# Rescheduling of gate projections, normalisation and merge-weight preparation in the plans of the last two attention units

A Trainium2 kernel in raw Bass, reviewed for correctness before it was run.

## The reference

~~~python
import math
import jax, jax.numpy as jnp
from jax import lax
import numpy as np
D_MODEL = 1024
BATCH = 1
SEQ = 1024
DEPTH = 1
DEC_BATCH = 1
DEC_SEQ = 64
PAST_LEN = 1024
CHUNK = 64
Q_BLOCK = 128
H_A = 8
DH_A = 64
H_B = 4
DH_B = 64
DV_B = 2 * DH_B
W_A = H_A * DH_A
W_B = H_B * DV_B
D_FF = 2816
CONV_W = 3
EPS = 1e-6
LAYER_IDX = 1
LAMBDA_INIT = 0.8 - 0.6 * math.exp(-0.3 * (LAYER_IDX - 1))
ALIBI_SLOPES = np.array([2.0 ** (-8.0 * (i + 1) / H_B) for i in range(H_B)], dtype=np.float32)
SPLIT_POINTS = [W_A, 2 * W_A, 3 * W_A, 3 * W_A + H_A,
                3 * W_A + H_A + W_B, 3 * W_A + H_A + 2 * W_B, 3 * W_A + H_A + 3 * W_B,
                3 * W_A + H_A + 3 * W_B + D_MODEL]
N_IN = 3 * W_A + H_A + 3 * W_B + 2 * D_MODEL
kernel_name = 'hybrid_fox_diff_convffn_stream_step'
def rms_norm(x, g):
    xf = x.astype(jnp.float32)
    y = xf * lax.rsqrt(jnp.mean(xf * xf, axis=-1, keepdims=True) + EPS)
    return (y * g.astype(jnp.float32)).astype(x.dtype)
def mixer_inputs(x, g_attn, w_in, b_f, qn_a, kn_a, qn_b, kn_b):
    B, T, _ = x.shape
    z = rms_norm(x, g_attn) @ w_in
    qa, ka, va, fa, qb, kb, vb, gate_a, gate_b = jnp.split(z, SPLIT_POINTS, axis=-1)
    qa = rms_norm(qa.reshape(B, T, H_A, DH_A), qn_a)
    ka = rms_norm(ka.reshape(B, T, H_A, DH_A), kn_a)
    va = va.reshape(B, T, H_A, DH_A)
    logf = jax.nn.log_sigmoid((fa + b_f).astype(jnp.float32))
    qb = rms_norm(qb.reshape(B, T, H_B, 2, DH_B), qn_b)
    kb = rms_norm(kb.reshape(B, T, H_B, 2, DH_B), kn_b)
    vb = vb.reshape(B, T, H_B, DV_B)
    return qa, ka, va, logf, qb, kb, vb, gate_a, gate_b
def fox_attend(q, cq, qpos, k, v, ck, kpos):
    s = jnp.einsum('bqhd,bshd->bhqs', q, k).astype(jnp.float32) * (DH_A ** -0.5)
    decay = jnp.swapaxes(cq, 1, 2)[..., :, None] - jnp.swapaxes(ck, 1, 2)[..., None, :]
    mask = kpos[None, :] <= qpos[:, None]
    s = jnp.where(mask, s + decay, -jnp.inf)
    p = jax.nn.softmax(s, axis=-1)
    return jnp.einsum('bhqs,bshd->bqhd', p.astype(v.dtype), v)
def diff_lambda(lq1, lk1, lq2, lk2):
    f32 = jnp.float32
    return (jnp.exp(jnp.sum(lq1.astype(f32) * lk1.astype(f32)))
            - jnp.exp(jnp.sum(lq2.astype(f32) * lk2.astype(f32))) + LAMBDA_INIT)
def diff_attend(q, qpos, k, v, kpos, lam):
    s = jnp.einsum('bqhmd,bshmd->bhmqs', q, k).astype(jnp.float32) * (DH_B ** -0.5)
    dist = jnp.abs(qpos[:, None] - kpos[None, :]).astype(jnp.float32)
    slopes = jnp.asarray(ALIBI_SLOPES)[:, None, None, None]
    mask = (kpos // CHUNK)[None, :] <= (qpos // CHUNK)[:, None]
    s = jnp.where(mask, s - slopes * dist, -jnp.inf)
    p = jax.nn.softmax(s, axis=-1)
    a = p[:, :, 0] - lam * p[:, :, 1]
    return jnp.einsum('bhqs,bshe->bqhe', a.astype(v.dtype), v)
def branch_merge(x, oa, ob, gate_a, gate_b, subln_b, w_oa, w_ob, w_out):
    B, T, _ = x.shape
    ob = rms_norm(ob, subln_b) * (1.0 - LAMBDA_INIT)
    ya = oa.reshape(B, T, W_A) @ w_oa
    yb = ob.reshape(B, T, W_B) @ w_ob
    m = jax.nn.sigmoid(gate_a) * ya + jax.nn.sigmoid(gate_b) * yb
    return x + m @ w_out
def conv_ffn(x, prev_u, g_ffn, w_up, conv_w, conv_b, w_down):
    T = x.shape[1]
    u = rms_norm(x, g_ffn) @ w_up
    up = jnp.concatenate([prev_u, u], axis=1)
    c = conv_w[0] * up[:, :T] + conv_w[1] * up[:, 1:T + 1] + conv_w[2] * up[:, 2:T + 2] + conv_b
    a, b = jnp.split(c, 2, axis=-1)
    out = (jax.nn.silu(a) * b) @ w_down
    return x + out, up[:, -(CONV_W - 1):]
def setup_inputs(seed: int = 0) -> dict:
    key = jax.random.key(seed)
    keys = jax.random.split(key, 28)
    def n(i, shape, scale):
        return scale * jax.random.normal(keys[i], shape, jnp.float32)
    return {
        'x_prompt': n(0, (BATCH, SEQ, D_MODEL), 1.0),
        'x_sample': n(1, (DEC_BATCH, DEC_SEQ, D_MODEL), 1.0),
        'cache_a_k': n(2, (DEC_BATCH, PAST_LEN, H_A, DH_A), 1.0),
        'cache_a_v': n(3, (DEC_BATCH, PAST_LEN, H_A, DH_A), 1.0),
        'cache_a_logf': jax.nn.log_sigmoid(2.0 + n(4, (DEC_BATCH, PAST_LEN, H_A), 1.0)),
        'cache_b_k': n(5, (DEC_BATCH, PAST_LEN, H_B, 2, DH_B), 1.0),
        'cache_b_v': n(6, (DEC_BATCH, PAST_LEN, H_B, DV_B), 1.0),
        'state_ffn_conv': n(7, (DEC_BATCH, CONV_W - 1, 2 * D_FF), 1.0),
        'g_attn': 1.0 + n(8, (D_MODEL,), 0.1),
        'w_in': n(9, (D_MODEL, N_IN), D_MODEL ** -0.5),
        'b_f': 2.0 + n(10, (H_A,), 0.5),
        'qn_a': 1.0 + n(11, (DH_A,), 0.1),
        'kn_a': 1.0 + n(12, (DH_A,), 0.1),
        'qn_b': 1.0 + n(13, (DH_B,), 0.1),
        'kn_b': 1.0 + n(14, (DH_B,), 0.1),
        'lambda_q1': n(15, (DH_B,), 0.1),
        'lambda_k1': n(16, (DH_B,), 0.1),
        'lambda_q2': n(17, (DH_B,), 0.1),
        'lambda_k2': n(18, (DH_B,), 0.1),
        'subln_b': 1.0 + n(19, (DV_B,), 0.1),
        'w_oa': n(20, (W_A, D_MODEL), W_A ** -0.5),
        'w_ob': n(21, (W_B, D_MODEL), W_B ** -0.5),
        'w_out': n(22, (D_MODEL, D_MODEL), D_MODEL ** -0.5),
        'g_ffn': 1.0 + n(23, (D_MODEL,), 0.1),
        'w_up': n(24, (D_MODEL, 2 * D_FF), D_MODEL ** -0.5),
        'conv_w': n(25, (CONV_W, 2 * D_FF), CONV_W ** -0.5),
        'conv_b': n(26, (2 * D_FF,), 0.01),
        'w_down': n(27, (D_FF, D_MODEL), D_FF ** -0.5),
    }
def reference(x_prompt, x_sample, cache_a_k, cache_a_v, cache_a_logf, cache_b_k, cache_b_v,
              state_ffn_conv, g_attn, w_in, b_f, qn_a, kn_a, qn_b, kn_b,
              lambda_q1, lambda_k1, lambda_q2, lambda_k2, subln_b, w_oa, w_ob, w_out,
              g_ffn, w_up, conv_w, conv_b, w_down):
    lam = diff_lambda(lambda_q1, lambda_k1, lambda_q2, lambda_k2)
    B, T, _ = x_prompt.shape
    qa, ka, va, logf, qb, kb, vb, ga, gb = mixer_inputs(x_prompt, g_attn, w_in, b_f, qn_a, kn_a, qn_b, kn_b)
    c = jnp.cumsum(logf, axis=1)
    pos = jnp.arange(T)
    nb = T // Q_BLOCK
    blk = lambda a: jnp.swapaxes(a.reshape((B, nb, Q_BLOCK) + a.shape[2:]), 0, 1)
    unblk = lambda a: jnp.swapaxes(a, 0, 1).reshape((B, T) + a.shape[3:])
    pos_blk = pos.reshape(nb, Q_BLOCK)
    oa = unblk(lax.map(lambda t: fox_attend(t[0], t[1], t[2], ka, va, c, pos), (blk(qa), blk(c), pos_blk)))
    ob = unblk(lax.map(lambda t: diff_attend(t[0], t[1], kb, vb, pos, lam), (blk(qb), pos_blk)))
    x1 = branch_merge(x_prompt, oa, ob, ga, gb, subln_b, w_oa, w_ob, w_out)
    y_prompt, p_conv = conv_ffn(x1, jnp.zeros((B, CONV_W - 1, 2 * D_FF), x1.dtype), g_ffn, w_up, conv_w, conv_b, w_down)
    Ts = x_sample.shape[1]
    P = cache_a_k.shape[1]
    qa_s, ka_s, va_s, logf_s, qb_s, kb_s, vb_s, ga_s, gb_s = mixer_inputs(x_sample, g_attn, w_in, b_f, qn_a, kn_a, qn_b, kn_b)
    qpos = P + jnp.arange(Ts)
    kpos = jnp.arange(P + Ts)
    ka_all = jnp.concatenate([cache_a_k.astype(ka_s.dtype), ka_s], axis=1)
    va_all = jnp.concatenate([cache_a_v.astype(va_s.dtype), va_s], axis=1)
    c_all = jnp.cumsum(jnp.concatenate([cache_a_logf.astype(jnp.float32), logf_s], axis=1), axis=1)
    kb_all = jnp.concatenate([cache_b_k.astype(kb_s.dtype), kb_s], axis=1)
    vb_all = jnp.concatenate([cache_b_v.astype(vb_s.dtype), vb_s], axis=1)
    oa_s = fox_attend(qa_s, c_all[:, P:], qpos, ka_all, va_all, c_all, kpos)
    ob_s = diff_attend(qb_s, qpos, kb_all, vb_all, kpos, lam)
    x1s = branch_merge(x_sample, oa_s, ob_s, ga_s, gb_s, subln_b, w_oa, w_ob, w_out)
    y_sample, s_conv = conv_ffn(x1s, state_ffn_conv.astype(x1s.dtype), g_ffn, w_up, conv_w, conv_b, w_down)
    return (y_prompt, y_sample,
            ka, va, logf.astype(x_prompt.dtype), kb, vb, p_conv,
            ka_s, va_s, logf_s.astype(x_sample.dtype), kb_s, vb_s, s_conv)
_drawn_inputs = setup_inputs
def setup_inputs(seed=0):
    import zlib
    import numpy as np
    out = dict(_drawn_inputs(seed))
    spreads = {}
    factors = {'cache_a_logf': 4.407, 'qn_a': 3.28, 'lambda_k2': 4.028, 'conv_b': 8.0}
    for name, (base, spread) in spreads.items():
        noise = np.random.default_rng([zlib.crc32(name.encode()), seed]).standard_normal(out[name].shape)
        drawn = base * np.exp(spread * noise) if base else spread * noise
        out[name] = __import__('jax').numpy.asarray(drawn.astype(out[name].dtype))
    for name, factor in factors.items():
        out[name] = (out[name] * factor).astype(out[name].dtype)
    return out
~~~

## The kernel before

This version passed the check below.

Parts that the change does not touch are left out, as marked.

~~~python
import math
from contextlib import ExitStack
import concourse.bass as bass
from concourse import mybir
F32 = mybir.dt.float32
F32R = mybir.dt.float32r
F16 = mybir.dt.float16
BF16 = mybir.dt.bfloat16
I32 = mybir.dt.int32
ALU = mybir.AluOpType
ACT = mybir.ActivationFunctionType
AX = mybir.AxisListType.X
P = 128
D = 1024
T_P = 1024
T_S = 64
T = T_P + T_S
PAST = 1024
KB = D // P
DH = 64
H_A = 8
W_A = 512
W_B = 512
D_FF = 2816
FB = D_FF // P
EPS = 1e-6
LAMBDA_INIT = 0.8 - 0.6 * math.exp(-0.3 * (1 - 1))
BIG = 2.0 ** 100
P_SCALE = 2.0 ** 14
EXPONENT = 0x7F800000
ONE_EXP = 1 << 23
NT = 9
CHUNKS = [(0, 364), (364, 364), (728, 360)]
Z_QA, Z_KA, Z_VA, Z_F = 0, W_A, 2 * W_A, 3 * W_A
Z_QB = 3 * W_A + H_A
Z_KB, Z_VB = Z_QB + W_B, Z_QB + 2 * W_B
Z_G = Z_QB + 3 * W_B
UNITS = 8
TILES = [7, 6, 5, 8, 4, 3, 2, 1, 0]
GROUPS = [8, 7, 7]
PASSES = [(0, 0), (0, 1), (1, 0)]
PROLOGUE_PLAN = ["F0", "Q0", "F1", "Q1", "F2", ("WP", 2), ("WS", 2), ("W", "K"), "Q2", ("CLOG",), ("FORGET",),
                 "K0", "K1", "K2", ("W", "V"), "SQ0", "SQ1", "SQ2", "SK0", "SK1", "SK2", "KC0", "KC1",
                 ("WA", 0), ("WA", 1), ("X", 0), "V0", ("X", 1), "V1", ("NORM",), ("X", 2), "V2", ("VA",), ("X", 3),
                 "VT0", "VT1", "VT2", "VS0", ("VB",), ("X", 4), ("X", 5), ("X", 6), ("X", 7), ("WP", 3), ("WS", 3), ("SCALE",),
                 ("SPLIT", 0, 1), "KT0", "KT1", "KT2", ("WFIRST",), ("SPLIT", 2)]
AHEAD = 4
PROLOGUE_JOBS = [x for x in PROLOGUE_PLAN if isinstance(x, str)]
PROLOGUE_BLOCKS = {"F": (1, 1, 1), "Q": (2, 0, 0), "K": (3, 1, 2), "V": (4, 0, 3), "FIRST": (5, 0, 0)}
BATCHES = {"late": (0, 2), "early": (2, 5)}
MERGE_WEIGHTS_AT = (7, 8)
LOW_AT = [3, 4, 5, 6, 7, 2, 1, 0]
def unit_plan(kind, nxt, short=False):
    if nxt:
        slots = {"first": [("WA", 2), "Q0"], "second": [("WA", 3), ("WA", 4), "Q1", ("WP", 0)],
                 "third": [("WS", 0), "Q2"], (0, 0): ["V0"], (0, 1): ["SQ0"], (1, 0): ["V1"],
                 (1, 1): ["CS0", "SQ1"], (2, 0): ["V2"], (2, 1): ["SQ2"],
                 (3, 0): ["K0"], (3, 1): ["K1", "SK0"], (4, 0): ["K2", "SK1"],
                 (4, 1): ["SK2", "VT0"], (5, 0): ["VT1", "VT2"], (5, 1): ["G00"], (6, 0): ["VS0"],
                 (6, 1): ["G01"], (7, 0): ["G02"], (7, 1): ["KC0"],
                 (8, 0): ["G10", "KC1", "KT0", "KT1", "KT2", ("WA", 0), ("WA", 1)],
                 (8, 1): ["G11", ("WP", 1), ("WS", 1)],
                 "end": ["G12", "OT0", "OT1", "OT2"]}
        if short:
            slots.update({(6, 1): [], (7, 0): ["G01"], (8, 0): ["KC1", "KT0", "KT1", "KT2", ("WA", 0), ("WA", 1)],
                          (8, 1): [("WP", 1), ("WS", 1)], "end": ["G02", "OT0", "OT1", "OT2"]})
    else:
        slots = {"first": ["G20"], "second": ["G21"], "third": ["G22"], (0, 0): ["G00"], (1, 0): ["G01"], (1, 1): ["CS0"],
                 (2, 0): ["G02"], (3, 0): ["G10"], (4, 0): ["G11"], (5, 0): ["G12"], "end": ["OT0", "OT1", "OT2"]}
    at_once = {"CS0": [("CB",)]}
    then = {"CS0": [("VC",)], **({"VT2": [("ROOT",)]} if nxt else {})}
    later = {"VS0": [("VB",)], "CS0": [("VCL",)], **({"V2": [("VA",)], "VT2": [("RD",)], "KC0" if short else "G02": [("SCALE",)]} if nxt else {})}
    for a, b in WEIGHTS_AFTER[nxt].items():
        then[a] = then.get(a, []) + [("H", b)]
        later[a] = later.get(a, []) + [("L", b)]
    acts, pending = [], []
    plan = [("GS",)]
    def jobs(slot):
        for n in slots.get(slot, []):
            if isinstance(n, tuple):
                plan.append(n)
                continue
            plan.append(("J", n))
            plan.extend(at_once.get(n, []))
            acts.extend(then.get(n, []))
            pending.extend(later.get(n, []))
    def act_flush():
        plan.extend(acts)
        acts.clear()
    def flush():
        act_flush()
        plan.extend(pending)
        pending.clear()
    def scores(n, c):
        if n < NT and c < len(KEY_CHUNKS[TILES[n]]):
            plan.append(("S", TILES[n], c))
    maps = 2 if kind == "A" else 1
    scores(0, 0)
    jobs("first")
    scores(0, 1)
    jobs("second")
    plan.append(("E", TILES[0]))
    act_flush()
    scores(1, 0)
    if kind == "B":
        plan.append(("C", TILES[0]))
    flush()
    jobs("third")
    scores(1, 1)
    for n, i in enumerate(TILES):
        if not nxt and n == NT - 1:
            plan.append(("OS", 0))
            plan.append(("OS", 1))
        plan.append(("T", i, 0))
        if n:
            plan.append(("AV", TILES[n - 1], maps - 1))
        split_tail = n + 1 < NT and len(KEY_CHUNKS[TILES[n + 1]]) == 3
        if n + 1 < NT and not split_tail:
            plan.append(("E", TILES[n + 1]))
        if kind == "B" and n > 1:
            plan.append(("SQO", TILES[n - 2]))
        if kind == "B" and 4 <= n < NT - 1:
            plan.append(("C", TILES[n + 1]))
        if split_tail and kind == "B":
            act_flush()
            scores(n + 1, 2)
            plan.append(("E", TILES[n + 1]))
        flush()
        jobs((n, 0))
        if split_tail and kind == "A":
            scores(n + 1, 2)
        if kind == "A":
            plan.append(("T", i, 1))
        if split_tail and kind == "A":
            plan.append(("E", TILES[n + 1]))
        if kind == "B" and n < 4:
            plan.append(("C", TILES[n + 1]))
        act_flush()
        scores(n + 2, 0)
        if kind == "A":
            plan.append(("AV", i, 0))
        flush()
        if nxt and n == 8:
            plan.append(("SPLIT", 0, 1))
        jobs((n, 1))
        scores(n + 2, 1)
        if not nxt and n in MERGE_WEIGHTS_AT:
            plan.append(("W3", MERGE_WEIGHTS_AT.index(n)))
        if n == 0:
            plan.append(("CA",))
    plan.append(("AV", TILES[-1], maps - 1))
    flush()
    if kind == "B":
        plan.append(("SQO", TILES[-2]))
        plan.append(("SQO", TILES[-1]))
    plan.append(("OFIN",))
    if nxt:
        plan.append(("H", "FIRST"))
        plan.append(("L", "FIRST"))
    jobs("end")
    if nxt:
        plan.append(("SPLIT", 2))
    assert not pending and not acts
    return plan
WEIGHTS_AFTER = {True: {"Q0": "V", "V1": "K", "K2": "G0", "G01": "G1"}, False: {"G00": "G1"}}
BLOCKS = {True: ["Q", "V", "K", "G0", "G1"], False: ["G0", "G1"]}
SLOT = {"FIRST": 0, "Q": 0, "V": 1, "K": 0, "G0": 0, "G1": 1, "G2": 1}
HOME = {"FIRST": 0, "Q": 0, "V": 1, "K": 2, "G0": 3, "G1": 4}
LAST_HOME = {"G0": 0, "G1": 1}
def plan_index(plan):
    job, item, exp, grp = {}, {}, {}, {}
    for it in plan:
        if it[0] == "J":
            job[it[1]] = len(job) + 1
        elif it[0] == "S":
            i, c = it[1:]
            for m in range(2):
                item[i, c, m] = len(item) + 1
        elif it[0] == "E":
            for m in range(2):
                exp[it[1], m] = len(exp) + 1
        elif it[0] == "T":
            grp[it[1:]] = len(grp) + 1
    assert len(item) == ITEMS and len(exp) == 2 * NT
    return job, item, exp, grp
def keys_of(i):
    return PAST + T_S if i == 8 else P * (i + 1)
KEY_CHUNKS = {i: [(c, min(512, keys_of(i) - c)) for c in range(0, keys_of(i), 512)] for i in range(NT)}
ITEMS = 2 * sum(len(c) for c in KEY_CHUNKS.values())
assert ITEMS % 3 == 0
def build(nc, ins, outs):
    ctx = ExitStack()
    sem = lambda n: ctx.enter_context(nc.semaphore(n))
    (x_p, x_s, c_ak, c_av, c_alogf, c_bk, c_bv, st_conv, g_attn, w_in, b_f, qn_a, kn_a, qn_b, kn_b,
     l_q1, l_k1, l_q2, l_k2, subln, w_oa, w_ob, w_out, g_ffn, w_up, conv_w, conv_b, w_down) = ins
    (y_p, y_s, p_ak, p_av, p_alogf, p_bk, p_bv, p_conv, s_ak, s_av, s_alogf, s_bk, s_bv, s_conv) = outs
    w_in_v = w_in.rearrange("(k p) n -> p k n", p=P)
    def heads(a, tiles):
        if len(a.shape) == 5:
            return a.rearrange("o (t p) u m d -> u (o p) t (m d)", t=tiles)
        if a.shape[3] == P:
            return a.rearrange("o (t p) u d -> u (o p) t d", t=tiles)
        return a.rearrange("o (t p) (u h) d -> u (o p) t (h d)", t=tiles, h=2)
    x_scr = nc.dram_tensor("x_scr", (KB, P, T), F32).ap()
    gate_scr = nc.dram_tensor("gate_scr", (16, P, T), F32).ap()
    c_scr = nc.dram_tensor("c_scr", (2, H_A, T), F32).ap()
    ms_scr = nc.dram_tensor("ms_scr", (4, T), F32).ap()
    rt_scr = nc.dram_tensor("rt_scr", (4, T), F32).ap()
    def alloc(stack):
        return (lambda n, s, d=F32: stack.enter_context(nc.sbuf_tensor(n, s, d)),
                lambda n, s: stack.enter_context(nc.psum_tensor(n, s, F32)))
    sb, pb = alloc(ctx)
    ident = sb("ident", [P, P])
    vecs = sb("vecs", [P, 6 * 44 + 16])
    taps = [vecs[:, 44 * i:44 * i + 44] for i in range(3)]
    cbias = vecs[:, 132:176]
    cstate = vecs[:, 176:264]
    gain_attn, gain_ffn = vecs[:, 264:272], vecs[:, 272:280]
    small = sb("small", [P, 48])
    eps_t = small[:, 0:1]
    gq_a, gk_a, gq_b, gk_b = (small[:, i:i + 1] for i in range(1, 5))
    sub_g = small[:, 5:6]
    neg_lam = small[:, 6:7]
    den = [small[:, 8 + 2 * x:10 + 2 * x] for x in range(2)]
    rden = [small[:, 12 + 2 * x:14 + 2 * x] for x in range(2)]
    sumsq = small[:, 16:25]
    rsub = small[:, 26:35]
    meansq = sb("meansq", [P, 4 * T // P])
    root = sb("root", [P, 4 * T // P])
    inv0 = sb("inv0", [P, NT])
    smin = sb("smin", [P, 12])
    norm_a = sb("norm_a", [P, NT, 2])
    scl = sb("scl", [P, 16])
    v_peak, v_scale, v_inv = scl[:, 0:1], scl[:, 2:3], scl[:, 3:4]
    c_peak, c_scale, c_inv = scl[:, 6:7], scl[:, 8:9], scl[:, 9:10]
    o_inv = scl[:, 10:11]
    sub_inv = scl[:, 11:13]
    p_scale_b = small[:, 45:46]
    p_inv_b = small[:, 46:47]
    bf_t = small[0:H_A, 36:37]
    one_t = small[:, 40:41]
    ones_b = sb("ones_b", [P, P], BF16)
    peak_b = sb("peak_b", [P, 4], BF16)
    f_scl = sb("f_scl", [P, 32])
    f_top, f_scale, f_next, f_inv = (f_scl[:, 2 * i:2 * i + 2] for i in range(4))
    x_top, x_scale, x_inv = (f_scl[:, 8 + i:9 + i] for i in range(3))
    x_gain = f_scl[:, 16:24]
    x_peaks = sb("x_peaks", [P, 3 * KB])
    w_scl = sb("w_scl", [P, 64])
    w_top, w_scale, w_inv, w_more = (w_scl[:, 6 * i:6 * i + 6] for i in range(4))
    x_ss, x_rms, x_rs = (w_scl[:, 34 + 9 * i:43 + 9 * i] for i in range(3))
    last_inv = w_scl[:, 32:34]
    peak_w = sb("peak_w", [P, 8], BF16)
    xact = ExitStack()
    banks = [pb(f"bank{i}", [P, 512]) for i in range(2)]
    psS = pb("psS", [P, 3 * 512])
    psT = pb("psT", [P, 2 * 512])
    psO = pb("psO", [P, 512])
    TGROUPS = [range(0, 3), range(3, 6), range(6, 9)]
    ring_u = [banks[0], banks[1], psS[:, 0:512], psS[:, 512:1024], psS[:, 1024:1536], psO]
    ring_d = [banks[0], banks[1], psO]
    sb_n, _ = alloc(xact)
    xn = [sb_n("xn_hi", [P, KB, T], F16), sb_n("xn_lo", [P, KB, T], F16)]
    wraw_0 = sb_n("wraw_0", [P, KB, P])
    wsp = [[sb_n(f"w_{'hl'[h]}{s}", [P, KB, P], F16) for h in range(2)] for s in range(2)]
    ident_r = sb_n("ident_r", [P, P], F32R)
    mask_r = sb_n("mask_r", [P, P], F32R)
    half_ones = sb_n("half_ones", [P, P])
    wraw = [wraw_0[:]] + [sb_n(f"wraw_{i}", [P, KB, P])[:] for i in range(1, 5)]
    s1 = ExitStack()
    sb1, _ = alloc(s1)
    xT = sb1("xT", [P, KB, T])
# ... lines 273 to 346 left out
    TU = T + 4
# ... lines 348 to 371 left out
    S = {n: sem(n) for n in names}
# ... lines 373 to 381 left out
    PLANS = [unit_plan("A" if u < 4 else "B", u < 7, u == 6) for u in range(UNITS)]
    INDEX = [plan_index(p) for p in PLANS]
    JOBS1 = PROLOGUE_JOBS
    J_START = [len(JOBS1) + sum(len(INDEX[v][0]) for v in range(u)) for u in range(UNITS)]
# ... lines 386 to 424 left out
    def _(sp):
# ... lines 426 to 454 left out
        sp.wait_ge(S["wl_d"], 4)
        def cols(base, first, u):
            if isinstance(u, int):
                at = base + (u - first) * P
                return w_in_v[:, :, at:at + P]
            lo = base - first * P
            view = w_in_v[:, :, lo % P:lo % P + (5128 - lo % P) // P * P].rearrange("p k (u c) -> u p k c", c=P)
            return view[u + lo // P]
# ... lines 463 to 480 left out
        for u in range(UNITS - 1):
            body(Unit(u, "A" if u < 4 else "B", True))
        wait(sp, "pj_f", J_START[7] + INDEX[7][0]["G12"])
        oa = w_oa.rearrange("(k p) (i s c) -> i s p k c", p=P, c=P, s=2)
        ob = w_ob.rearrange("(k p) (i s c) -> i s p k c", p=P, c=P, s=2)
# ... lines 486 to 514 left out
    def _(pool):
# ... lines 516 to 572 left out
        pool.memset(o_tm[0:DH, 8, :], 0.0).then_inc(S["vpad"], 1)
        store_kv("k", "A", 0, k_tm, J1["KT2"])
        store_kv("v", "A", 0, v_tm, J1["VT2"])
        def body(U):
            u, loc = U.u, (U.u if U.kind == "A" else U.u - 4)
# ... lines 578 to 584 left out
            if U.nxt:
                store_kv("v", nk, un, v_tm, U.j0 + U.job["VT2"])
                store_kv("k", nk, un, k_tm, U.j0 + U.job["KT2"])
                if nk == "A":
                    hold(pool, "s_d", U.s0 + ITEMS, "hold_pool")
                    load_cum(un)
            for g, of, job in ((1, 6, "G22"), (0, u, "G02"), (1, u, "G12")):
                if job not in U.job:
                    continue
# ... lines 594 to 599 left out
        units(pool, body)
        pool.wait_ge(S["pj_f"], J_START[7] + INDEX[7][0]["G12"])
        pool.wait_ge(S["av_f"], 72 + 36)
        pool.wait_ge(S["st_g0"], 16 * 8)
        pool.wait_ge(S["st_g1"], 16 * 8)
        pool.wait_ge(S["om_d"], 36)
        pool.wait_ge(S["pj_d"], J_START[7] + INDEX[7][0]["OT2"])
        for fb in range(KB):
            wait(pool, "gmul", 3 * fb)
# ... lines 609 to 632 left out
    def _(pe):
        def mm(out, w, x, first, last, **kw):
            return pe.matmul(out, w, x, start=first, stop=last, **kw)
        def split_product(out, ws, xs, kblocks, tok, lo=0, hi=None):
            steps = [(k, ab) for k in kblocks for ab in PASSES]
# ... lines 638 to 655 left out
        def job(name, n, idx, base_of, U=None, lo=0, hi=None):
# ... lines 657 to 680 left out
            elif kind == "VT":
                pe.wait_ge(S["pj_d"], base_of("V2"))
                r = transposed(bank, zv, TGROUPS[c])
            elif kind in ("VS", "CS"):
# ... lines 685 to 737 left out
        for it in PROLOGUE_PLAN:
# ... lines 739 to 754 left out
            elif it[0] == "X":
# ... lines 756 to 765 left out
                r.then_inc(S["xT_f"], 1)
            elif it == ("WP", 2):
                pe.wait_ge(S["vecD"], 1)
                spread_weights(psO, 4, 2, 4)
            elif it[0] == "WP":
                pe.wait_ge(S["xe_d"], 4)
                spread_weights(psT, 6, *BATCHES["late"])
        pe.wait_ge(S["xe_a"], 4)
        def body(U):
# ... lines 775 to 777 left out
            for it in U.plan:
# ... lines 779 to 811 left out
                elif it[0] == "T":
# ... lines 813 to 831 left out
                    r.then_inc(S["t_f"], 1)
                elif it[0] == "WP" and it[1]:
                    pe.wait_ge(S["tl_d"], U.g0 + len(U.grp))
                    spread_weights(psT, u * 5 + 11, *BATCHES["late"])
                elif it[0] == "WP":
                    pe.wait_ge(S["spl_d"], u * 3 + 3)
                    spread_weights(psO, u * 5 + 9, *BATCHES["early"])
# ... lines 839 to 996 left out
    def _(act):
# ... lines 998 to 1096 left out
        def split_qkv(U=None, parts=(0, 1, 2)):
            if U is None:
# ... lines 1099 to 1101 left out
                else:
                    act.wait_ge(S["pj_d"], J1["VT2"])
                    act.wait_ge(S["vpad"], 2)
            else:
# ... lines 1106 to 1108 left out
                else:
                    act.wait_ge(S["av_f"], U.g0 + (18 if U.kind == "A" else 9))
                    act.wait_ge(S["pj_d"], U.j0 + U.job["VT2"])
            for part in parts:
                if part == 2:
# ... lines 1114 to 1166 left out
        for it in PROLOGUE_PLAN:
# ... lines 1168 to 1192 left out
            elif it[0] == "WFIRST":
                w_high(*PROLOGUE_BLOCKS["FIRST"][1:], 3, "pj_f", J1["V2"])
            elif it[0] == "NORM":
                norm_roots()
# ... lines 1197 to 1199 left out
        def body(U):
            u = U.u
            for it in U.plan:
# ... lines 1203 to 1238 left out
                elif it[0] == "H":
                    name = it[1]
                    before = {"V": U.j0, "K": U.j0 + U.job.get("Q2", 0), "G0": U.j0 + U.job.get("K2", 0),
                              "G1": U.j0 + U.job["V2" if U.nxt else "G22"], "FIRST": U.j0 + U.job["G02"]}[name]
                    w_high(SLOT[name], HOME[name] if U.nxt else LAST_HOME[name], U.scaled(name), "pj_f", before)
                elif it[0] == "ROOT":
# ... lines 1245 to 1256 left out
                elif it[0] == "W3":
                    w3_high(it[1], 32, "pj_f", U.j0 + U.job["G12"])
                elif it[0] == "OS":
                    if it[1] == 0:
# ... lines 1261 to 1275 left out
        act.wait_ge(S["of_d"], UNITS)
        act.wait_ge(S["pj_d"], last + INDEX[7][0]["OT2"])
        for k in range(4, UNITS):
            out_high(k)
# ... lines 1280 to 1395 left out
    def _(dve):
# ... lines 1397 to 1517 left out
        def peak_of_v(U=None):
            dve.wait_ge(S["pj_d"], J1["V2"] if U is None else U.j0 + U.job["V2"])
            dve.tensor_reduce(out=v_peak, in_=zv[:, 0:T_P], axis=AX, op=ALU.max,
                              apply_absolute_value=True).then_inc(S["va_d"], 1)
        def scale_v(U=None):
            dve.wait_ge(S["pj_d"], J1["VS0"] if U is None else U.j0 + U.job["VS0"])
            to_b = U is not None and U.next_kind == "B"
            scale_of("vb_d", v_scale, v_inv, 0 if U is None else U.u * 8 + 8, p_inv_b if to_b else 1.0 / P_SCALE)
# ... lines 1526 to 1528 left out
        LINKS = 13
        for it in PROLOGUE_PLAN:
# ... lines 1531 to 1558 left out
            elif it[0] == "W" and it[1] in ("K", "V"):
                w_low(*PROLOGUE_BLOCKS[it[1]][1:], PROLOGUE_BLOCKS[it[1]][0])
            elif it[0] == "WA":
                w_peak(it[1], 2)
            elif it == ("WS", 2):
                w_power(2, psO, (2, 4), w_more[:, 0:2])
                dve.tensor_scalar(w_more[:, 3:5], w_more[:, 3:5], 0.5, None, ALU.mult).then_inc(S["gs_d"], 1)
            elif it[0] == "WS":
                w_power(3, psT, BATCHES["late"], w_more[:, 0:2])
            elif it[0] == "X":
                k = it[1]
                if k % 2:
                    dve.wait_ge(S["xT_f"], k + 1)
                    dve.tensor_copy(xT[:, k, 0:T_P], psT[:])
                    dve.tensor_copy(xT[:, k, T_P:T], psO[:, 0:T_S]).then_inc(S["xe_d"], 1)
            elif it[0] == "VA":
                peak_of_v()
            elif it[0] == "VB":
                scale_v()
            elif it[0] == "WFIRST":
                w_low(0, 0, 5)
            elif it[0] == "NORM":
                invert_roots()
            elif it[0] == "SCALE":
                normalize()
            elif it[0] == "SPLIT":
                split_qkv(parts=it[1:])
        def body(U):
# ... lines 1587 to 1589 left out
            for it in U.plan:
# ... lines 1591 to 1613 left out
                elif it[0] == "CB":
                    dve.wait_ge(S["pj_d"], U.j0 + U.job["CS0"])
                    scale_of("cb2_d", c_scale, c_inv, u * 8 + 4, p_inv_b if U.kind == "B" else 1.0 / P_SCALE)
                elif it[0] == "VCL":
                    dve.wait_ge(S["vch_d"], u + 1)
                    scaled_rest(vc_hl[:, :, 1, :], vc_raw, c_scale, vc_hl[:, :, 0, :])
                    scaled_rest(v_hl[:, 8, 1, :], v_tm[:, 8, :], c_scale, v_hl[:, 8, 0, :]).then_inc(S["vcl_d"], 1)
                elif it[0] == "WA":
                    w_peak(it[1], u + (3, 3, 2, 2, 1)[it[1]])
                elif it[0] == "WS":
                    lo, hi = BATCHES[("early", "late")[it[1]]]
                    w_power(U.batch(it[1]), psT if it[1] else psO, (lo, hi), w_more[:, lo:hi])
                elif it[0] == "VA":
                    peak_of_v(U)
                elif it[0] == "VB":
                    scale_v(U)
                elif it[0] == "S":
# ... lines 1631 to 1686 left out
                elif it[0] == "L":
                    w_low(SLOT[it[1]], HOME[it[1]] if U.nxt else LAST_HOME[it[1]], U.block(it[1]))
                elif it[0] == "RD":
                    invert_roots(U)
                elif it[0] == "SCALE":
                    normalize(U)
                elif it[0] == "SPLIT":
# ... lines 1694 to 1833 left out
        for gi, ng in enumerate(GROUPS):
            def pair_of(i, more, later):
                dve.wait_ge(S["fi_d"], i + (f0 + 1))
                for h in range(2):
# ... lines 1838 to 1881 left out
                if not more:
                    dve.wait_ge(S["w3h"], i * 2 + (blk + 4))
                    rest(wsp3[1][1][:], wraw3[1][:], wsp3[1][0][:]).then_inc(S["w3l"], 1)
                if later:
                    peak(0, i * 16 + (64 + 16 * (blk // 2 + 3)))
                dve.wait_ge(S["gh_d"], i + (f0 + 1))
# ... lines 1888 to 1934 left out
_INS = ["x_prompt", "x_sample", "cache_a_k", "cache_a_v", "cache_a_logf", "cache_b_k", "cache_b_v",
# ... lines 1936 to 1938 left out
_OUTS = [(1, T_P, D), (1, T_S, D),
         (1, T_P, 8, 64), (1, T_P, 8, 64), (1, T_P, 8), (1, T_P, 4, 2, 64), (1, T_P, 4, 128), (1, 2, 2 * D_FF),
         (1, T_S, 8, 64), (1, T_S, 8, 64), (1, T_S, 8), (1, T_S, 4, 2, 64), (1, T_S, 4, 128), (1, 2, 2 * D_FF)]
def kernel(**inputs):
# ... lines 1943 to 1948 left out
    for name in _INS:
        a = _np.ascontiguousarray(inputs[name])
        arrays[f"in_{name}"] = a
        ins.append(nc.dram_tensor(f"in_{name}", a.shape, _mybir.dt.from_np(a.dtype), kind="ExternalInput").ap())
    for i, shape in enumerate(_OUTS):
        outs.append(nc.dram_tensor(f"out_{i}", shape, _mybir.dt.float32, kind="ExternalOutput").ap())
# ... lines 1955 to 1958 left out
~~~

## The change

The change rebalances projection work in the last two of the eight attention units. In the short unit (u = 6), G00 and G01 move later and the normalisation step runs as soon as the VS0 job is done. In the final unit the gate projections are packed into earlier slots, so G12 finishes one tile sooner. The merge weights can then be split at tiles 6 and 7 instead of 7 and 8, which takes that work off the tail.

~~~diff
--- before.py
+++ after.py
@@ -47,9 +47,9 @@
 AHEAD = 4
 PROLOGUE_JOBS = [x for x in PROLOGUE_PLAN if isinstance(x, str)]
 PROLOGUE_BLOCKS = {"F": (1, 1, 1), "Q": (2, 0, 0), "K": (3, 1, 2), "V": (4, 0, 3), "FIRST": (5, 0, 0)}
 BATCHES = {"late": (0, 2), "early": (2, 5)}
-MERGE_WEIGHTS_AT = (7, 8)
+MERGE_WEIGHTS_AT = (6, 7)
 LOW_AT = [3, 4, 5, 6, 7, 2, 1, 0]
 def unit_plan(kind, nxt, short=False):
     if nxt:
         slots = {"first": [("WA", 2), "Q0"], "second": [("WA", 3), ("WA", 4), "Q1", ("WP", 0)],
@@ -61,16 +61,14 @@
                  (8, 0): ["G10", "KC1", "KT0", "KT1", "KT2", ("WA", 0), ("WA", 1)],
                  (8, 1): ["G11", ("WP", 1), ("WS", 1)],
                  "end": ["G12", "OT0", "OT1", "OT2"]}
         if short:
-            slots.update({(6, 1): [], (7, 0): ["G01"], (8, 0): ["KC1", "KT0", "KT1", "KT2", ("WA", 0), ("WA", 1)],
-                          (8, 1): [("WP", 1), ("WS", 1)], "end": ["G02", "OT0", "OT1", "OT2"]})
+            slots.update({(5, 1): [], (6, 1): [], (7, 0): ["G00"], (8, 0): ["G01", "KC1", "KT0", "KT1", "KT2", ("WA", 0), ("WA", 1)], (8, 1): [("WP", 1), ("WS", 1)], "end": ["G02", "OT0", "OT1", "OT2"]})
     else:
-        slots = {"first": ["G20"], "second": ["G21"], "third": ["G22"], (0, 0): ["G00"], (1, 0): ["G01"], (1, 1): ["CS0"],
-                 (2, 0): ["G02"], (3, 0): ["G10"], (4, 0): ["G11"], (5, 0): ["G12"], "end": ["OT0", "OT1", "OT2"]}
+        slots = {"first": ["G20"], "second": ["G21"], "third": ["G22"], (0, 0): ["G00", "G01"], (1, 0): ["G02"], (1, 1): ["CS0"], (2, 0): ["G10"], (3, 0): ["G11"], (4, 0): ["G12"], "end": ["OT0", "OT1", "OT2"]}
     at_once = {"CS0": [("CB",)]}
     then = {"CS0": [("VC",)], **({"VT2": [("ROOT",)]} if nxt else {})}
-    later = {"VS0": [("VB",)], "CS0": [("VCL",)], **({"V2": [("VA",)], "VT2": [("RD",)], "KC0" if short else "G02": [("SCALE",)]} if nxt else {})}
+    later = {"VS0": [("VB",)], "CS0": [("VCL",)], **({"V2": [("VA",)], "VT2": [("RD",)], "VS0" if short else "G02": [("SCALE",)]} if nxt else {})}
     for a, b in WEIGHTS_AFTER[nxt].items():
         then[a] = then.get(a, []) + [("H", b)]
         later[a] = later.get(a, []) + [("L", b)]
     acts, pending = [], []
~~~

## The check

The check is the build for the chip, then a run in the instruction-level simulator with its race detector on. The run must end, and the outputs must be finite and agree with the reference within bounds. The ways it can end:

A. it passes
B. a data race: two accesses to the same memory (SBUF, PSUM or DRAM) that nothing orders, a PSUM bank conflict among them
C. a semaphore race: a wait that different increments can meet, or an increment or clear that is not ordered with a wait and can change what the wait sees
D. deadlock or hang: instructions wait on each other for ever, whether the build finds the cycle, the simulator stops, or the run times out
E. NaN or inf turns up in an output or on the way
F. wrong values: finite, but they differ from the reference by more than the check allows
G. a read of memory that was never written or still holds another tile's data, or an access out of bounds
H. the build refuses the kernel: no space, an operand or instruction that the hardware rules do not allow, or a check of the builder such as low-precision accumulation
I. the chip stops the program with an error

## The review, before the run

**Least trusted place: the `later` table for the short unit.** The new line is `later = {"VS0": [("VB",)], "CS0": [("VCL",)], **({"V2": [("VA",)], "VT2": [("RD",)], "VS0" if short else "G02": [("SCALE",)]} if nxt else {})}`.
- With `short` true, the unpacked dictionary holds the key `"VS0"`, which the outer literal already used. Python keeps the later value, so `later["VS0"]` is `[("SCALE",)]` and `("VB",)` is gone.
- The old key was `"KC0"`, which collided with nothing. The `WEIGHTS_AFTER` loop appends with `later.get(a, []) + ...`, but this line overwrites.
- `short` is true only for u = 6, from `unit_plan("A" if u < 4 else "B", u < 7, u == 6)`. Unit 6's plan therefore has a VS0 job but no VB item.
- `plan_index` does not notice: it asserts only the number of score items and exponentials. The closing `assert not pending and not acts` also holds.

**What VB does.** On the vector engine, `("VB",)` calls `scale_v(U)`. That runs `scale_of("vb_d", v_scale, v_inv, U.u * 8 + 8, ...)`, which computes the scale for the next unit's values.

The fourth argument is the base of a running count:
- The prologue call has base 0.
- CB in unit u has base `u * 8 + 4`.
- VB in unit u has base `u * 8 + 8`.
- So each call advances the count by 4.

The body of `scale_of` is not shown. A chain of dependent VectorE steps needs such waits, because the Trainium skill (VectorE: DVE Perf Modes) says the drain alone does not make a same-engine read-after-write safe.

**Counts after the change.**
- Prologue VB brings the count to 4, and units 0 to 5 add 8 each, giving 52.
- Unit 6's CB brings it to 56. Its VB should bring it to 60 but never runs.
- Unit 7's CB starts from base 7·8 + 4 = 60, so its internal waits ask for values above 60 while the count stands at 56. No other VB exists, since unit 7 has no VS0 job.
- `vb_d` also ends one VB signal short. The likely consumer is the value split of `split_qkv` in unit 6, where ACT has a special case `if part == 2`. ACT would then stop at unit 6's `("SPLIT", ...)`, before unit 7's scores can start.

Either way a wait is never met and the engines behind it stop. The stale `v_scale` would probably not fail by itself, since scale and inverse still match, so a hang comes before wrong values.

**Other moves checked.**
- SCALE after VS0 at (6,0): RD is flushed after VT2 at (5,0), so the inverse roots precede it in DVE order. KT0 to KT2 at (8,0) still come later. Safe in order.
- G00 at (7,0) and G01 at (8,0) in unit 6: the G0 weights are split after K2 at (4,0), well before. Safe.
- The G1 split follows G01, so L G1 now comes after `("WA", 0)` and `("WA", 1)` on DVE. They use homes 0 and 1 while G1 uses home 4. The hidden load waits leave a small doubt.
- H FIRST waits on `U.job["G02"]`, and G02 is still in "end". Unchanged.
- Unit 7 G00 and G01 together at (0,0): both use slot 0, and H G1 waits for G22, issued in "third". G10 at (2,0) follows the H and L flush. Safe.
- Unit 7 W3 at n = 6 and 7: ACT's high split waits for G12, now at (4,0), so the plan order agrees. The SP and Pool gates use the indexed G12 as well. Safe as far as shown.
- Job numbers are rebuilt by `plan_index`, so the visible `pj_f` and `pj_d` waits follow the new order. The job counts are unchanged (unit 6 still has G00, G01 and G02).
- No shape, dtype or allocation changes, so the build should accept the kernel.

A race from the reordered weight splits is the main alternative.

Chances: A 4%, B 4%, C 2%, D 85%, E 1%, F 2%, G 1%, H 1%, I 0%.

Forecast: D.

## The result

The version deadlocked.

~~~text
DeadlockException: Deadlock detected!
simulate(): machine quiescent with 42 timeline(s) still parked — deadlock:
  core 0 I-12975: parked on SemWait { wait: SyncWait { sync_type: semaphore, id: 221, ant_name: Some("vb_d"), wait_mode: sem_ge_imm, wait_value: Some(8), wait_reg: None }, receive_overhead_ns: 8 }
  core 0 I-12978: parked on DeviceAcquire { device: Engine { engine: Activation, component: WAIT_STAGE }, role: OTHER, parts: DeviceParts { mask: 65535, mode: 0 } }
  core 0 I-16078: parked on SemWait { wait: SyncWait { sync_type: semaphore, id: 165, ant_name: Some("sph_d"), wait_mode: sem_ge_imm, wait_value: Some(24), wait_reg: None }, receive_overhead_ns: 7 }
  core 0 I-16080: parked on DeviceAcquire { device: Engine { engine: DVE, component: WAIT_STAGE }, role: OTHER, parts: DeviceParts { mask: 65535, mode: 0 } }
  core 0 I-232: parked on SemWait { wait: SyncWait { sync_type: semaphore, id: 146, ant_name: Some("pj_f"), wait_mode: sem_ge_imm, wait_value: Some(272), wait_reg: None }, receive_overhead_ns: 0 }
  core 0 I-687: parked on SemWait { wait: SyncWait { sync_type: semaphore, id: 147, ant_name: Some("pj_d"), wait_mode: sem_ge_imm, wait_value: Some(265), wait_reg: None }, receive_overhead_ns: 8 }
  core 0 I-7328: parked on DeviceAcquire { device: Engine { engine: PE, component: WAIT_STAGE }, role: OTHER, parts: DeviceParts { mask: 65535, mode: 0 } }
  core 0 I-7328: parked on SemWait { wait: SyncWait { sync_type: semaphore, id: 150, ant_name: Some("s_d"), wait_mode: sem_ge_imm, wait_value: Some(211), wait_reg: None }, receive_overhead_ns: 29 }
  core 0 I-7329: parked on DeviceAcquire { device: Engine { engine: PE, component: WAIT_STAGE }, role: OTHER, parts: DeviceParts { mask: 65535, mode: 0 } }
  core 0 I-7330: parked on DeviceAcquire { device: Engine { engine: PE, component: WAIT_STAGE }, role: OTHER, parts: DeviceParts { mask: 65535, mode: 0 } }
  core 0 I-7331: parked on DeviceAcquire { device: Engine { engine: PE, component: WAIT_STAGE }, role: OTHER, parts: DeviceParts { mask: 65535, mode: 0 } }
  core 0 I-7332: parked on DeviceAcquire { device: Engine { engine: PE, component: WAIT_STAGE }, role: OTHER, parts: DeviceParts { mask: 65535, mode: 0 } }
  core 0 I-7333: parked on DeviceAcquire { device: Engine { engine: PE, component: WAIT_STAGE }, role: OTHER, parts: DeviceParts { mask: 65535, mode: 0 } }
  core 0 I-7335: parked on DeviceAcquire { device: Engine { engine: PE, component: WAIT_STAGE }, role: OTHER, parts: DeviceParts { mask: 65535, mode: 0 } }
[cut]
~~~

## The repair

A later version passed the same check. Against the failing version:

~~~diff
--- before.py
+++ after.py
@@ -56,24 +56,24 @@
                  "third": [("WS", 0), "Q2"], (0, 0): ["V0"], (0, 1): ["SQ0"], (1, 0): ["V1"],
                  (1, 1): ["CS0", "SQ1"], (2, 0): ["V2"], (2, 1): ["SQ2"],
                  (3, 0): ["K0"], (3, 1): ["K1", "SK0"], (4, 0): ["K2", "SK1"],
                  (4, 1): ["SK2", "VT0"], (5, 0): ["VT1", "VT2"], (5, 1): ["G00"], (6, 0): ["VS0"],
                  (6, 1): ["G01"], (7, 0): ["G02"], (7, 1): ["KC0"],
                  (8, 0): ["G10", "KC1", "KT0", "KT1", "KT2", ("WA", 0), ("WA", 1)],
                  (8, 1): ["G11", ("WP", 1), ("WS", 1)],
                  "end": ["G12", "OT0", "OT1", "OT2"]}
         if short:
-            slots.update({(5, 1): [], (6, 1): [], (7, 0): ["G00"], (8, 0): ["G01", "KC1", "KT0", "KT1", "KT2", ("WA", 0), ("WA", 1)], (8, 1): [("WP", 1), ("WS", 1)], "end": ["G02", "OT0", "OT1", "OT2"]})
+            slots.update({(6, 1): [], (7, 0): ["G01"], (8, 0): ["KC1", "KT0", "KT1", "KT2", ("WA", 0), ("WA", 1)], (8, 1): ["G02", ("WP", 1), ("WS", 1)], "end": ["OT0", "OT1", "OT2"]})
     else:
-        slots = {"first": ["G20"], "second": ["G21"], "third": ["G22"], (0, 0): ["G00", "G01"], (1, 0): ["G02"], (1, 1): ["CS0"], (2, 0): ["G10"], (3, 0): ["G11"], (4, 0): ["G12"], "end": ["OT0", "OT1", "OT2"]}
+        slots = {"first": ["G20"], "second": ["G21"], "third": ["G22"], (0, 0): ["G00"], (1, 0): ["G01"], (1, 1): ["CS0"], (2, 0): ["G02"], (3, 0): ["G10"], (4, 0): ["G11", "G12"], "end": ["OT0", "OT1", "OT2"]}
     at_once = {"CS0": [("CB",)]}
     then = {"CS0": [("VC",)], **({"VT2": [("ROOT",)]} if nxt else {})}
-    later = {"VS0": [("VB",)], "CS0": [("VCL",)], **({"V2": [("VA",)], "VT2": [("RD",)], "VS0" if short else "G02": [("SCALE",)]} if nxt else {})}
+    later = {"VS0": [("VB",)], "CS0": [("VCL",)], **({"V2": [("VA",)], "VT2": [("RD",)], "G01" if short else "G02": [("SCALE",)]} if nxt else {})}
     for a, b in WEIGHTS_AFTER[nxt].items():
         then[a] = then.get(a, []) + [("H", b)]
         later[a] = later.get(a, []) + [("L", b)]
     acts, pending = [], []
     plan = [("GS",)]
     def jobs(slot):
         for n in slots.get(slot, []):
             if isinstance(n, tuple):
                 plan.append(n)
~~~

## Why

**Fault.** The cause is one key in the `later` table: `"VS0": [("VB",)], ... **({..., "VS0" if short else "G02": [("SCALE",)]} if nxt else {})`. When `short` is true, the unpacked dictionary repeats the key `"VS0"`. Python keeps the later value, so `("SCALE",)` replaces `("VB",)`. Only unit 6 has `short` true, so only unit 6 loses its VB item, although its VS0 job is still there. No assert shown counts VB items.

**Arithmetic.**
- `scale_v` runs once in the prologue and should run once in each of units 0 to 6, since unit 7 has no VS0 job. If each call raises `vb_d` by one, the final value should be 1 + 7 = 8. Without unit 6's call it stays at 7.
- The first line of the message is a wait for `vb_d` at 8, and the next parked instruction stands in the Activation wait stage. Only unit 6's VB could have supplied that eighth increment.
- If the split signals `sph_d` three times per unit, the prologue and units 0 to 5 give 21. The awaited 24 is then part 2 of unit 6's split.
- `ITEMS` is 2 × (4·1 + 4·2 + 3) = 30, so `s_d` 211 is unit 7's first score item.
- The prologue has 27 jobs, units 0 to 5 have 34 each and unit 6 has 31. `J_START[7]` is therefore 262. The waits on `pj_d` 265 and `pj_f` 272 are unit 7's G22 and G12.

**Order of events.** In DVE's code order, VB belongs after VS0 at slot (6,0). `("SPLIT", 2)` is the last item of unit 6, and unit 7 follows. DVE passes the place of VB without raising `vb_d`.

ACT then reaches part 2 of unit 6's split and waits for 8. No later instruction can provide it. DVE reaches its own part of `("SPLIT", 2)` and waits for ACT's `sph_d`. PE, already in unit 7, waits for `s_d` 211, which lies after the split in DVE's order. The waits on unit 7's jobs stand behind PE and DVE. The root is a missing increment, not a cycle.

**Repair.** The line that removes the fault is `"G01" if short else "G02": [("SCALE",)]`. G01 is not a key of the outer literal, so VB survives. `WEIGHTS_AFTER` also adds `("L", "G1")` under G01, but through `later.get(a, []) + ...`, which appends. The eighth increment exists again, so this cures the fault.

Moving G01 back to (7,0) belongs with that choice of key. In the failing version G01 sits at (8,0) ahead of KT0 to KT2. A SCALE keyed to it would be flushed only after those jobs are planned. At (7,0) it is flushed before (7,1). That the KT jobs need SCALE first is an inference, because their code is left out.

Putting G00 back at (5,1), moving G02 to (8,1) and respreading unit 7's gate jobs have nothing to do with this hang. `MERGE_WEIGHTS_AT = (6, 7)` is unchanged by the repair, and that version passed.

A smaller repair is to keep the key and make the value `[("VB",)] + ([("SCALE",)] if short else [])`, dropping the colliding entry for the short plan alone while the other plans that have a next unit keep `"G02": [("SCALE",)]` (not run).

**Not settled.** The bodies of `scale_of` and the value split are left out, the message is cut, and no actual semaphore value is printed. No run shows the failing version's other slot moves with VB restored.

## On a chip

Yes: the eighth `vb_d` increment is absent from the program itself, so ScalarE would wait for ever and the run would end in a timeout. This rests on the code and on the Trainium skill (Debugging Trainium Hangs), which names unsatisfiable semaphore waits as a cause of hangs; no run on a chip is shown.

## The review in hindsight

The review named the fault and the letter. The step that decided it was reading `later` as Python evaluates it: the unpacked `"VS0"` overwrites the outer one, "so `later["VS0"]` is `[("SCALE",)]` and `("VB",)` is gone". It then asked what VB signals. Its guess that ACT stops in unit 6's value split fits the wait for `vb_d` at 8.

Two small flaws remain. It gave equal room to a second stopping place, unit 7's CB with its base of 60. That place is never reached, because DVE is held earlier, at `("SPLIT", 2)`. Counting `vb_d` itself, eight calls expected against seven, would have given the exact wait if each call raises it by one.

It also said ACT would stop "before unit 7's scores can start". The plan has `("SPLIT", 0, 1)` earlier than `("SPLIT", 2)`, and PE is parked on `s_d` 211. This fits PE having already entered unit 7.

## What to carry to other kernels

When a schedule is held in a table merged from several dictionaries, check every key that a change makes conditional against the keys already there, since a repeated key silently replaces its work. Then count each item per unit for every variant of the plan and set that against the semaphore totals its waiters expect. Asserts that count only some kinds of item do not catch one of another kind that has dropped out.
